# A change to a kernel

A Trainium2 kernel in Tile. Each change is traced through the code before it is run; then its result is given, and at the end why.

## The inputs

From the reference program:

~~~python
D_MODEL = 1024
BATCH = 1
SEQ = 256
DEPTH = 1
MEM_LEN = 256
HEAD_DIM = 64
LRU_WIDTH = D_MODEL // 2
LRU_BLOCKS = 8
LRU_BLOCK_W = LRU_WIDTH // LRU_BLOCKS
CONV_W = 4
LRU_C = 8.0
MOBA_HEADS = 4
MOBA_WIDTH = MOBA_HEADS * HEAD_DIM
MOBA_BLOCK = 256
MOBA_TOPK = 3
Q_CHUNK = 128
MEM_HEADS = 4
MEM_WIDTH = MEM_HEADS * HEAD_DIM
MIX_WIDTH = LRU_WIDTH + MOBA_WIDTH + MEM_WIDTH
IN_WIDTH = 2 * LRU_WIDTH + 3 * MOBA_WIDTH + MEM_WIDTH
D_FF = ((8 * D_MODEL // 3 + 127) // 128) * 128
NORM_EPS = 1e-6
kernel_name = "hymba_rglru_moba_memxattn_macaron"
_drawn_inputs = setup_inputs
def setup_inputs(seed: int = 0) -> dict:
    key = jax.random.key(seed)
    ks = jax.random.split(key, 24)
    def normal(k, shape, scale):
        return jax.random.normal(k, shape, jnp.float32) * scale
    def gain(k, n):
        return 1.0 + 0.02 * jax.random.normal(k, (DEPTH, n), jnp.float32)
    u = jax.random.uniform(ks[12], (DEPTH, LRU_WIDTH), jnp.float32, minval=0.9, maxval=0.999)
    a0 = u ** (1.0 / LRU_C)
    lam = jnp.log(a0) - jnp.log1p(-a0)
    return {
        "x": normal(ks[0], (BATCH, SEQ, D_MODEL), 1.0),
        "mem": normal(ks[1], (BATCH, MEM_LEN, D_MODEL), 1.0),
        "ffn1_norm": gain(ks[2], D_MODEL),
        "ffn1_w_in": normal(ks[3], (DEPTH, D_MODEL, 2 * D_FF), D_MODEL ** -0.5),
        "ffn1_w_out": normal(ks[4], (DEPTH, D_FF, D_MODEL), D_FF ** -0.5),
        "mix_norm": gain(ks[5], D_MODEL),
        "mem_norm": gain(ks[6], D_MODEL),
        "w_in": normal(ks[7], (DEPTH, D_MODEL, IN_WIDTH), D_MODEL ** -0.5),
        "lru_conv_w": normal(ks[8], (DEPTH, CONV_W, LRU_WIDTH), CONV_W ** -0.5),
        "lru_conv_b": normal(ks[9], (DEPTH, LRU_WIDTH), 0.01),
        "lru_a_w": normal(ks[10], (DEPTH, LRU_BLOCKS, LRU_BLOCK_W, LRU_BLOCK_W), LRU_BLOCK_W ** -0.5),
        "lru_a_b": normal(ks[11], (DEPTH, LRU_BLOCKS, LRU_BLOCK_W), 0.01),
        "lru_x_w": normal(ks[13], (DEPTH, LRU_BLOCKS, LRU_BLOCK_W, LRU_BLOCK_W), LRU_BLOCK_W ** -0.5),
        "lru_x_b": normal(ks[14], (DEPTH, LRU_BLOCKS, LRU_BLOCK_W), 0.01),
        "lru_lambda": lam,
        "moba_q_norm": gain(ks[15], HEAD_DIM),
        "moba_k_norm": gain(ks[16], HEAD_DIM),
        "mem_w_kv": normal(ks[17], (DEPTH, D_MODEL, 2 * MEM_WIDTH), D_MODEL ** -0.5),
        "mem_q_norm": gain(ks[18], HEAD_DIM),
        "mem_k_norm": gain(ks[19], HEAD_DIM),
        "w_out": normal(ks[20], (DEPTH, MIX_WIDTH, D_MODEL), MIX_WIDTH ** -0.5),
        "ffn2_norm": gain(ks[21], D_MODEL),
        "ffn2_w_in": normal(ks[22], (DEPTH, D_MODEL, 2 * D_FF), D_MODEL ** -0.5),
        "ffn2_w_out": normal(ks[23], (DEPTH, D_FF, D_MODEL), D_FF ** -0.5),
    }
def setup_inputs(seed=0):
    import zlib
    import numpy as np
    out = dict(_drawn_inputs(seed))
    spreads = {}
    factors = {'ffn1_norm': 6.277,
     'mix_norm': 6.405,
     'mem_norm': 8.0,
     'lru_conv_b': 9.424,
     'lru_a_b': 64.0,
     'lru_x_b': 55.219,
     'moba_q_norm': 8.0,
     'moba_k_norm': 8.0,
     'mem_q_norm': 8.0,
     'mem_k_norm': 8.0,
     'ffn2_norm': 21.656}
    for name, (base, spread) in spreads.items():
        noise = np.random.default_rng([zlib.crc32(name.encode()), seed]).standard_normal(out[name].shape)
        drawn = base * np.exp(spread * noise) if base else spread * noise
        out[name] = __import__('jax').numpy.asarray(drawn.astype(out[name].dtype))
    for name, factor in factors.items():
        out[name] = (out[name] * factor).astype(out[name].dtype)
    return out
~~~

## The kernel

This version passes the check below.

~~~python
from contextlib import ExitStack, contextmanager
import concourse.bass as bass
import concourse.tile as tile
from concourse import mybir
from concourse._compat import with_exitstack
from concourse.masks import make_identity
F32 = mybir.dt.float32
F32R = mybir.dt.float32r
I32 = mybir.dt.int32
AF = mybir.ActivationFunctionType
OP = mybir.AluOpType
AX = mybir.AxisListType
P = 128
D = 1024
SEQ = 256
NT = SEQ // P
KT = D // P
DFF = 2816
FC = 256
NFC = DFF // FC
HD = 64
NH = 4
LRU = 512
CT = LRU // P
EPS = 1e-6
NEG = -1e30
RAW_BUFS = 3
HOOKS = (0, 6, 9)
HL_BUFS = 7
AHEAD = 3
POOL = ((0, 1), (), (), ())
PLAN = dict(mk0=7, mkT0=7, mk1=6, mkT1=5, lxT0=8, lxT1=9, conv0=8, conv1=8, conv2=9, conv3=9, gate_a=10, gate_x=10,
            lru0=13, lru1=14, lru2=15, lru3=15, lru4=18, lru5=19, qkT0=11, qkT1=11, moba_s0=11, moba_s1=11, moba_y=17,
            cT0=15, cT1=15, mem_s0=15, mem_s1=15, mem_y=17, out0=21, out1=21)
WIDE = (0, 0, 0, 0, 0)
ORDER = (0, 2, 1, 3)
GELU_C = 0.7978845608028654
GELU_K = 0.044715
@with_exitstack
def hymba_layer(ctx, tc, x, mem, ffn1_norm, ffn1_w_in, ffn1_w_out, mix_norm, mem_norm, w_in,
                lru_conv_w, lru_conv_b, lru_a_w, lru_a_b, lru_x_w, lru_x_b, lru_lambda,
                moba_q_norm, moba_k_norm, mem_w_kv, mem_q_norm, mem_k_norm, w_out,
                ffn2_norm, ffn2_w_in, ffn2_w_out, out):
    nc = tc.nc
    pool = lambda name, bufs=1, **kw: ctx.enter_context(tc.tile_pool(name=name, bufs=bufs, **kw))
    cst = pool("cst")
    rawp = pool("raw", RAW_BUFS)
    hlp = pool("hl", HL_BUFS)
    resp = pool("res", 4)
    xtp = pool("xt", 1)
    cm = pool("cm", 2)
    big = pool("big", 6)
    sm = pool("sm", 4)
    ps_h = pool("ps_h", 2, space=bass.MemoryType.PSUM)
    ps_t = pool("ps_t", 2, space=bass.MemoryType.PSUM)
    ps_o = pool("ps_o", 4, space=bass.MemoryType.PSUM)
    mm = nc.tensor.matmul
    x2d = x.rearrange("b s d -> (b s) d")
    mem2d = mem.rearrange("b s d -> (b s) d")
    out2d = out.rearrange("b s d -> (b s) d")
    @contextmanager
    def in_order():
        traced = nc.cur_bb.bb.instructions
        at = len(traced)
        yield
        last = {}
        for i in traced[at:]:
            if i.engine in last:
                tc.add_manual_dep(i, last[i.engine], mybir.DependencyInfo(
                    mybir.DependencyClass.NoSync, mybir.DependencyReason.DATA), reason="in_order")
            last[i.engine] = i.name
    now, marks, tasks = [0], {}, []
    def at(name, fn, *args):
        step = marks["kv"] + PLAN[name]
        if step <= now[0]:
            fn(*args)
        else:
            tasks.append((step, fn, args))
    def run_tasks():
        for task in sorted((t for t in tasks if t[0] <= now[0]), key=lambda t: t[0]):
            tasks.remove(task)
            task[1](*task[2])
    class Unit:
        def __init__(self, tiles, loads):
            self.tiles, self.loads, self.raw = tiles, loads, None
        def load(self, part=None):
            if self.raw is None:
                self.raw = rawp.tile([P, 2048], F32, name="raw")
                self.todo = self.loads(self.raw)
            n = len(self.todo) if part is None else part
            for dst, src in self.todo[:n]:
                nc.sync.dma_start(dst, src)
            self.todo = self.todo[n:]
        def halve(self, i, ways=1, pool_ways=()):
            raw = self.raw[:, i * 1024:(i + 1) * 1024]
            hi = hlp.tile([P, 1024], F32R, name="whi")
            lo = hlp.tile([P, 1024], F32R, name="wlo")
            for w in range(ways):
                s = slice(w * 1024 // ways, (w + 1) * 1024 // ways)
                nc.scalar.activation(hi[:, s], raw[:, s], AF.Copy)
                sub = nc.gpsimd.tensor_sub if w in pool_ways else nc.vector.tensor_sub
                sub(lo[:, s], raw[:, s], hi[:, s].bitcast(F32))
                k = self.tiles // 2
                yield hi.rearrange("p (k n) -> p k n", k=k), lo.rearrange("p (k n) -> p k n", k=k)
    def finish(steps):
        for u in steps:
            pass
        return u
    def in_unit(w, c0s, width, k0, single=False):
        wv = w[0].rearrange("(k p) n -> p k n", p=P)
        def loads(raw):
            v = raw.rearrange("p (k s w) -> p k s w", k=4, w=width)
            if single:
                wide = wv.rearrange("p k (s n) -> p k s n", s=len(c0s))[:, :, :, c0s[0]:c0s[0] + width]
                return [(v[:, k], wide[:, k0 + k]) for k in range(4)]
            return [(v[:, :, s], wv[:, k0:k0 + 4, c0:c0 + width]) for s, c0 in enumerate(c0s)]
        return Unit(4, loads)
    def out_unit(w, r0):
        wv = w[0, r0:r0 + 2 * P, :].rearrange("(k p) n -> p k n", p=P)
        return Unit(2, lambda raw: [(raw.rearrange("p (k n) -> p k n", k=2), wv)])
    def split(dh, dl, src):
        nc.scalar.activation(dh, src, AF.Copy)
        nc.vector.tensor_sub(dl, src, dh.bitcast(F32))
    def rsqrt(ss, n, count, out):
        v = sm.tile([P, n], F32, name="var", tag="var")
        nc.gpsimd.tensor_scalar(v, ss, 1.0 / count, EPS, op0=OP.mult, op1=OP.add)
        nc.gpsimd.tensor_tensor(out, v, mhalf[:, :n], op=OP.pow)
    def row_scale(a, name):
        scr = cm.tile([P, D], mybir.dt.bfloat16, name="scr", tag="scr", bufs=1)
        ss = sm.tile([P, 1], F32, name="ss", tag="ss")
        nc.scalar.activation(scr, a, AF.Square, accum_out=ss)
        keep = sm.tile([P, 1], F32, name=name, tag="keep", bufs=16)
        rsqrt(ss, 1, D, keep)
        return keep
    def transposed(a, g, t, pre, src_pool=None):
        return finish(transposed_steps(a, g, t, pre, src_pool))
    def transposed_steps(a, g, t, pre, src_pool=None):
        pl = src_pool or xtp
        h = pl.tile([P, KT, P], F32R, name=f"{pre}h{t}", tag=f"xh{t}" if src_pool is None else "big")
        l = pl.tile([P, KT, P], F32R, name=f"{pre}l{t}", tag=f"xl{t}" if src_pool is None else "big")
        ps, ss = [], []
        for b in range(2):
            p = ps_t.tile([P, 4, P], F32, name="tp", tag="tp")
            ps.append(p)
            for k in range(4):
                nc.tensor.transpose(p[:, k, :], a[:, (4 * b + k) * P:(4 * b + k + 1) * P], ident)
            yield h, l
        for b in range(2):
            s = cm.tile([P, 4, P], F32, name="xg", tag="xg")
            ss.append(s)
            nc.vector.tensor_mul(s, ps[b], g[:, 4 * b:4 * b + 4, None].to_broadcast([P, 4, P]))
            yield h, l
        for b in range(2):
            nc.scalar.activation(h[:, 4 * b:4 * b + 4, :], ss[b], AF.Copy)
            yield h, l
        for b in range(2):
            ks = slice(4 * b, 4 * b + 4)
            nc.vector.tensor_sub(l[:, ks, :], ss[b], h[:, ks, :].bitcast(F32))
            yield h, l
    stream = []
    def project(units, xT, use, wide=False):
        hs = {}
        high, low = ((0, 0),), ((0, 1), (1, 0))
        def part(q):
            def go(u, ts=range(NT), parts=high + low):
                for t in ts:
                    if t not in hs:
                        hs[t] = (ps_o if wide else ps_h).tile([P, 512], F32, name="h", tag="o" if wide else "h")
                    x = xT()[t]
                    for k in range(2):
                        for i, j in parts:
                            mm(hs[t], lhsT=x[i][:, 2 * q + k, :], rhs=u[j][:, k, :],
                               start=q == k == i == j == 0, stop=q == 3 and k == 1 and i == 1)
                    if q == 3:
                        use(t, hs[t])
            return go
        for q in range(4):
            stream.append((units[q // 2], q % 2, part(q)))
    def ffn(xT, rs, w1, w2, first, done, hooks={}):
        st = {}
        def begin():
            st["cx"] = ExitStack()
            st["ff"] = st["cx"].enter_context(tc.tile_pool(name="ff", bufs=2))
            st["rh"], st["rr"] = [], []
            for t in range(NT):
                a = sm.tile([P, 1], F32, name="rh", tag="keep", bufs=16)
                nc.vector.tensor_scalar(a, rs[t], 0.5, None, op0=OP.mult)
                b = sm.tile([P, 1], F32, name="rr", tag="keep", bufs=16)
                nc.vector.tensor_mul(b, a, rs[t])
                st["rh"].append(a)
                st["rr"].append(b)
            st["o"] = [[None, None], [None, None]]
        def use(c):
            def go(t, h):
                if c == 0 and t == 0:
                    begin()
                ff = st["ff"]
                th = ff.tile([P, FC], F32, name="th", tag="th")
                nc.scalar.activation(th, h[:, :FC], AF.Tanh, scale=st["rh"][t])
                s1 = ff.tile([P, FC], F32, name="s1", tag="s1")
                nc.vector.scalar_tensor_tensor(s1, th, 1.0, h[:, :FC], op0=OP.add, op1=OP.mult)
                g = ff.tile([P, FC], F32, name="g", tag="g", bufs=3)
                nc.vector.scalar_tensor_tensor(g, h[:, FC:], st["rr"][t], s1, op0=OP.mult, op1=OP.mult)
                st["g", c, t] = g
                if c == 0 and t == 1:
                    turn(0)
            return go
        def turn(c):
            ff = st["ff"]
            p = ps_t.tile([P, 2, NT, P], F32, name="tp", tag="tp")
            for t in range(NT):
                for k in range(2):
                    nc.tensor.transpose(p[:, k, t, :], st["g", c, t][:, k * P:(k + 1) * P], ident)
            gh = ff.tile([P, 2, NT, P], F32R, name="gh", tag="gh")
            gl = ff.tile([P, 2, NT, P], F32R, name="gl", tag="gl")
            split(gh, gl, p)
            st["gT", c] = gh, gl
        def rows(c, k, t, hfs, u):
            gh, gl = st["gT", c]
            for hf in hfs:
                if c == k == 0:
                    st["o"][t][hf] = ps_o.tile([P, 512], F32, name="o", tag="o")
            for g, parts in ((gh, (0, 1)), (gl, (0,))):
                for hf in hfs:
                    for j in parts:
                        mm(st["o"][t][hf], lhsT=g[:, k, t, :], rhs=u[j][:, 0, hf * 512:(hf + 1) * 512],
                           start=c == k == 0 and g is gh and j == 0, stop=c == NFC - 1 and k == 1 and g is gl)
        def second(c, k):
            def go(u):
                if c < NFC - 1:
                    for t in range(NT):
                        rows(c, k, t, (0, 1), u)
                    if k == (c < NFC - 2):
                        turn(c + 1)
                    if k == 1:
                        hooks.get(c, lambda: None)()
                elif k == 0:
                    st["u"] = u
                else:
                    for t in range(NT):
                        for hf in range(2):
                            rows(c, 0, t, (hf,), st["u"])
                            rows(c, 1, t, (hf,), u)
                        done(t, st["o"][t])
                    st["cx"].close()
            return go
        for c in range(NFC):
            units = [in_unit(w1, (c * FC, DFF + c * FC), FC, k0, first and c == 0) for k0 in (0, 4)]
            project(units, xT, use(c), c == 1)
            if c > 0:
                unit = out_unit(w2, (c - 1) * FC)
                stream.extend((unit, k, second(c - 1, k)) for k in range(2))
        unit = out_unit(w2, (NFC - 1) * FC)
        stream.extend((unit, k, second(NFC - 1, k)) for k in range(2))
    ident = cst.tile([P, P], F32, name="ident")
    make_identity(nc, ident)
    mhalf = cst.tile([P, 2 * NH], F32, name="mhalf")
    nc.gpsimd.memset(mhalf, -0.5)
    gr = cst.tile([KT, P], F32, name="g1r")
    xs, xT, r1 = [], [None, None], [None, None]
    def load_x(t):
        a = resp.tile([P, D], F32, name=f"x{t}", tag="res")
        for q in range(2):
            nc.sync.dma_start(a[:, q * 512:(q + 1) * 512], x2d[t * P:(t + 1) * P, q * 512:(q + 1) * 512])
        xs.append(a)
    def rows_T(rows, n, name):
        p = ps_t.tile([P, n], F32, name="tp", tag="tp")
        nc.tensor.transpose(p, rows, ident[:n, :n])
        c = cst.tile([P, n], F32, name=name)
        nc.vector.tensor_copy(c, p)
        return c
    cols = {}
    def later(fn, *args):
        last = {i.engine: i for i in nc.cur_bb.bb.instructions}
        with ExitStack() as st:
            for e in (mybir.EngineType.SP, mybir.EngineType.Pool):
                st.enter_context(tc.issue_after(last[e]))
            fn(*args)
    def parameters():
        srcs = (("g2", mix_norm.rearrange("o (k p) -> (o k) p", p=P), KT),
                ("gm", mem_norm.rearrange("o (k p) -> (o k) p", p=P), KT),
                ("g3", ffn2_norm.rearrange("o (k p) -> (o k) p", p=P), KT),
                ("lam", lru_lambda.rearrange("o (k p) -> (o k) p", p=P), CT),
                ("cb", lru_conv_b.rearrange("o (k p) -> (o k) p", p=P), CT),
                ("cw", lru_conv_w.rearrange("o j (k p) -> (o j k) p", p=P), 4 * CT),
                ("ba", lru_a_b.rearrange("o (c s) d -> (o c) (s d)", s=2), CT),
                ("bx", lru_x_b.rearrange("o (c s) d -> (o c) (s d)", s=2), CT),
                ("nq", moba_q_norm, 1), ("nk", moba_k_norm, 1), ("nmq", mem_q_norm, 1), ("nmk", mem_k_norm, 1))
        n = sum(s[2] for s in srcs)
        rows = cst.tile([n, P], F32, name="prm")
        at = 0
        for name, src, k in srcs:
            if k > 1:
                nc.sync.dma_start(rows[at:at + k, :], src)
            else:
                for i in range(2):
                    nc.sync.dma_start(rows[at:at + 1, i * HD:(i + 1) * HD], src)
            cols[name] = slice(at, at + k)
            at += k
        pt = rows_T(rows, n, "prmT")
        for name in cols:
            cols[name] = pt[:, cols[name]]
        for name, w in (("wa", lru_a_w), ("wx", lru_x_w)):
            wt = cst.tile([P, CT, P], F32, name=name)
            nc.gpsimd.memset(wt, 0.0)
            for i in range(2):
                nc.sync.dma_start(wt[i * HD:(i + 1) * HD, :, i * HD:(i + 1) * HD],
                                    w[0].rearrange("(c s) i o -> s i c o", s=2)[i])
            cols[name] = wt
        for name in ("ba", "bx"):
            h = cst.tile([P, CT], F32, name=name + "h")
            nc.vector.tensor_scalar(h, cols[name], 0.5, None, op0=OP.mult)
            cols[name + "h"] = h
        for name, q, k in (("gb", "nq", "nk"), ("gc", "nmq", "nmk")):
            h = cst.tile([P, 1], F32, name=name)
            nc.vector.scalar_tensor_tensor(h, cols[q], 0.125, cols[k], op0=OP.mult, op1=OP.mult)
            cols[name] = h
        lam = cols["lam"]
        t0 = cst.tile([P, CT], F32, name="sp0")
        nc.scalar.activation(t0, lam, AF.Abs)
        e0 = cst.tile([P, CT], F32, name="sp1")
        nc.scalar.activation(e0, t0, AF.Exp, scale=-1.0)
        d0 = cst.tile([P, CT], F32, name="sp2")
        nc.vector.tensor_scalar(d0, e0, 2.0, None, op0=OP.add)
        nc.vector.reciprocal(d0, d0)
        y0 = cst.tile([P, CT], F32, name="sp3")
        nc.vector.tensor_mul(y0, e0, d0)
        y2 = cst.tile([P, CT], F32, name="sp4")
        nc.vector.tensor_mul(y2, y0, y0)
        acc = cst.tile([P, CT], F32, name="sp5")
        nc.vector.tensor_scalar(acc, y2, 1.0 / 17, None, op0=OP.mult)
        for m in (15, 13, 11, 9, 7, 5, 3):
            nc.vector.scalar_tensor_tensor(acc, acc, 1.0 / m, y2, op0=OP.add, op1=OP.mult)
        nc.vector.scalar_tensor_tensor(acc, acc, 1.0, y0, op0=OP.add, op1=OP.mult)
        nl = cst.tile([P, CT], F32, name="sp6")
        nc.vector.tensor_scalar(nl, lam, -1.0, 0.0, op0=OP.mult, op1=OP.max)
        sp2 = cst.tile([P, CT], F32, name="sp7")
        nc.vector.scalar_tensor_tensor(sp2, acc, 2.0, nl, op0=OP.mult, op1=OP.add)
        spm4 = cst.tile([P, CT], F32, name="sp8")
        nc.vector.tensor_scalar(spm4, sp2, -4.0, None, op0=OP.mult)
        nc.vector.tensor_scalar(sp2, sp2, 2.0, None, op0=OP.mult)
        cols["sp2"], cols["spm4"] = sp2, spm4
        dist = cm.tile([P, P], F32, name="dist", tag="xg")
        nc.gpsimd.iota(dist, pattern=[[-1, P]], base=0, channel_multiplier=1, allow_small_or_imprecise_dtypes=True)
        b_diag = cst.tile([P, NH, P], F32, name="b_diag")
        b_low = cst.tile([P, NH, P], F32, name="b_low")
        for i, h in enumerate(ORDER):
            slope = 2.0 ** (-8.0 * (h + 1) / NH)
            nc.gpsimd.tensor_scalar(b_low[:, i, :], dist, -slope, -slope * P, op0=OP.mult, op1=OP.add)
            nc.gpsimd.tensor_scalar(b_diag[:, i, :], dist, -slope, None, op0=OP.mult)
            nc.gpsimd.affine_select(out=b_diag[:, i, :], in_=b_diag[:, i, :], compare_op=OP.is_ge, fill=NEG,
                                    base=0, pattern=[[-1, P]], channel_multiplier=1)
        cols["b_diag"], cols["b_low"] = b_diag, b_low
    x1, xT1, r2 = [None, None], [None, None], [None, None]
    def after1(t, o):
        x1[t] = resp.tile([P, D], F32, name=f"xb{t}", tag="res")
        for hf in range(2):
            cs = slice(hf * 512, (hf + 1) * 512)
            nc.vector.scalar_tensor_tensor(x1[t][:, cs], o[hf], 0.5, xs[t][:, cs], op0=OP.mult, op1=OP.add)
        xT1[t] = transposed(x1[t], cols["g2"], t, "b")
        r2[t] = row_scale(x1[t], f"r2_{t}")
    mT, rm = [None, None], [None, None]
    def memory(t):
        a = resp.tile([P, D], F32, name=f"mem{t}", tag="res")
        nc.sync.dma_start(a, mem2d[t * P:(t + 1) * P, :])
        mT[t] = transposed(a, cols["gm"], t, "m", big)
        rm[t] = row_scale(a, f"rm_{t}")
    ffn(lambda: xT, r1, ffn1_w_in, ffn1_w_out, True, after1,
        {HOOKS[0]: lambda: later(parameters), HOOKS[1]: lambda: later(memory, 0), HOOKS[2]: lambda: later(memory, 1)})
    mix = ExitStack()
    L = {}
    def heads_T(name, src, n, dsts):
        wk = L["wk"]
        s3 = src.rearrange("p (h d) -> p h d", d=HD)
        sq = wk.tile([P, n, HD], F32, name="hsq", tag=f"hsq{n}")
        nc.scalar.activation(sq, s3, AF.Square)
        ss = sm.tile([P, n], F32, name="hss", tag="hss")
        nc.vector.tensor_reduce(ss, sq, axis=AX.X, op=OP.add)
        r = sm.tile([P, n], F32, name="hr", tag="hr")
        rsqrt(ss, n, HD, r)
        nc.vector.tensor_mul(sq, s3, r[:, :, None].to_broadcast([P, n, HD]))
        at(name, turn_heads, sq.rearrange("p h d -> p (h d)"), n, dsts)
    def turn_heads(qf, n, dsts):
        p = ps_t.tile([P, n // 2, P], F32, name="tp", tag="tp")
        for j in range(n // 2):
            nc.tensor.transpose(p[:, j, :], qf[:, j * P:(j + 1) * P], ident)
        for i, (dst, gain) in enumerate(dsts):
            if gain is None:
                nc.scalar.activation(dst, p[:, 2 * i:2 * i + 2, :], AF.Copy)
            else:
                nc.scalar.activation(dst, p[:, 2 * i:2 * i + 2, :], AF.Copy, scale=gain[:, 0:1])
    def evac(h, r, name, tag="ev", bufs=3):
        e = L["wk"].tile([P, 512], F32, name=name, tag=tag, bufs=bufs)
        nc.scalar.activation(e, h, AF.Copy, scale=r)
        return e
    def use_kv(t, h):
        if t == 0:
            L["wk"] = mix.enter_context(tc.tile_pool(name="mx", bufs=2))
            L["mkT"] = L["wk"].tile([P, 2, SEQ], F32, name="mkT", tag="mkT", bufs=1)
            L["mv"] = []
        e = evac(h, rm[t], f"mkv{t}", tag="mkv", bufs=2)
        at(f"mk{t}", heads_T, f"mkT{t}", e[:, :256], NH, [(L["mkT"][:, :, t * P:(t + 1) * P], None)])
        L["mv"].append(e[:, 256:])
    marks["kv"] = len(stream)
    project([in_unit(mem_w_kv, (0,), 512, k0) for k0 in (0, 4)], lambda: mT, use_kv, wide=WIDE[0])
    def mix_in(c0, use, wide):
        project([in_unit(w_in, (c0,), 512, k0) for k0 in (0, 4)], lambda: xT1, use, wide=wide)
    def use_x(t, h):
        if t == 0:
            xc = L["xc"] = big.tile([P, CT, 3 + SEQ], F32, name="xc", tag="xc", bufs=1)
            nc.gpsimd.memset(xc[:, :, 0:3], 0.0)
        e = evac(h, r2[t], f"lx{t}")
        at(f"lxT{t}", turn_x, t, e)
    def turn_x(t, e):
        xc = L["xc"]
        p = ps_t.tile([P, CT, P], F32, name="tp", tag="tp")
        for c in range(CT):
            nc.tensor.transpose(p[:, c, :], e[:, c * P:(c + 1) * P], ident)
        nc.scalar.activation(xc[:, :, 3 + t * P:3 + (t + 1) * P], p, AF.Copy)
        if t == 1:
            for c in range(CT):
                at(f"conv{c}", conv, c)
            at("gate_a", gates, "a")
            at("gate_x", gates, "x")
    def conv(c):
        xc, cw, cb = L["xc"], cols["cw"], cols["cb"]
        if c == 0:
            L["xb"] = big.tile([P, CT, SEQ], F32, name="xb", tag="big")
        xb = L["xb"][:, c, :]
        nc.vector.tensor_scalar(xb, xc[:, c, 3:3 + SEQ], cw[:, 3 * CT + c:3 * CT + c + 1], cb[:, c:c + 1],
                                op0=OP.mult, op1=OP.add)
        for j in (2, 1, 0):
            nc.vector.scalar_tensor_tensor(xb, xc[:, c, j:j + SEQ], cw[:, j * CT + c:j * CT + c + 1], xb,
                                           op0=OP.mult, op1=OP.add)
    def gates(name):
        xb = L["xb"]
        if name == "a":
            L["er"] = big.tile([P, CT, SEQ], F32, name="er", tag="big")
        g = L["t" + name] = big.tile([P, CT, SEQ], F32, name="t" + name, tag="big")
        w, b, bh = cols["w" + name], cols["b" + name], cols["b" + name + "h"]
        for half in range(2):
            p = ps_o.tile([P, 2, SEQ], F32, name="gp", tag="o")
            for j in range(2):
                c = 2 * half + j
                mm(p[:, j, :], lhsT=w[:, c, :], rhs=xb[:, c, :], start=True, stop=True)
            for j in range(2):
                c = 2 * half + j
                nc.scalar.activation(g[:, c, :], p[:, j, :], AF.Tanh, scale=0.5, bias=bh[:, c:c + 1])
                if name == "a":
                    nc.vector.tensor_scalar(L["er"][:, c, :], p[:, j, :], b[:, c:c + 1], 0.0, op0=OP.add, op1=OP.min)
        if name == "x":
            for n, fn in enumerate((rate, decay, decay2, drive, drive2, scan)):
                at(f"lru{n}", fn)
    def rate():
        er, ta = L["er"], L["ta"]
        nc.scalar.activation(er, er, AF.Exp)
        nc.scalar.activation(ta, ta, AF.Abs)
        nc.vector.scalar_tensor_tensor(ta, ta, 1.0, er, op0=OP.add, op1=OP.mult)
    def decay():
        ta = L["ta"]
        th = L["th"] = big.tile([P, CT, SEQ], F32, name="lth", tag="big")
        for c in range(CT):
            nc.scalar.activation(th[:, c, :], ta[:, c, :], AF.Tanh, scale=cols["sp2"][:, c:c + 1])
        for c in range(CT):
            nc.scalar.activation(ta[:, c, :], ta[:, c, :], AF.Exp, scale=cols["spm4"][:, c:c + 1])
    def decay2():
        ea, th = L["ta"], L["th"]
        m = L["m"] = big.tile([P, CT, SEQ], F32, name="lm", tag="big")
        nc.vector.tensor_scalar(ea, ea, 1.0, None, op0=OP.add)
        nc.vector.scalar_tensor_tensor(m, th, 1.0, ea, op0=OP.add, op1=OP.mult)
        nc.vector.scalar_tensor_tensor(m, m, 4.0, ea, op0=OP.subtract, op1=OP.mult)
    def drive():
        ea, th, m, tx = L["ta"], L["th"], L["m"], L["tx"]
        nc.vector.tensor_scalar(ea, m, -0.5, -1.0, op0=OP.mult, op1=OP.add)
        nc.scalar.activation(th, th, AF.Sqrt)
        nc.vector.scalar_tensor_tensor(tx, tx, 1.0, L["xb"], op0=OP.add, op1=OP.mult)
    def drive2():
        th, m, tx = L["th"], L["m"], L["tx"]
        nc.vector.scalar_tensor_tensor(m, m, -0.25, th, op0=OP.mult, op1=OP.mult)
        nc.vector.memset(m[:, :, 0:1], 0.5)
        nc.vector.tensor_mul(m, m, tx)
    def scan():
        hl = L["hl"] = L["xc"][:, :, 3:]
        for c in range(CT):
            nc.vector.tensor_tensor_scan(hl[:, c, :], L["ta"][:, c, :], L["m"][:, c, :], 0.0, op0=OP.mult, op1=OP.add)
    mix_in(0, use_x, WIDE[1])
    def softmax_rows(s, w, from_psum):
        nm = sm.tile([P, NH], F32, name="nm", tag="nm")
        sums = sm.tile([P, NH], F32, name="sums", tag="sums")
        if from_psum:
            pr = L["wk"].tile([P, NH, w], F32, name="pr", tag="pr", bufs=3)
            for j in range(2):
                nc.vector.tensor_reduce(nm[:, 2 * j:2 * j + 2], s[j], axis=AX.X, op=OP.max, negate=True)
        else:
            pr = s
            nc.vector.tensor_reduce(nm, s, axis=AX.X, op=OP.max, negate=True)
        for h in range(NH):
            i = s[h // 2][:, h % 2, :] if from_psum else s[:, h, :]
            nc.scalar.activation(pr[:, h, :], i, AF.Exp, bias=nm[:, h:h + 1], accum_out=sums[:, h:h + 1])
        rs = sm.tile([P, NH], F32, name="rsum", tag="rsum", bufs=8)
        nc.vector.reciprocal(rs, sums)
        return pr, rs
    def moba_scores(t):
        w = (t + 1) * P
        pr = L["wk"].tile([P, NH, w], F32, name="pr", tag="pr", bufs=3)
        for i in range(2):
            s = ps_o.tile([P, 2, w], F32, name="s", tag="o")
            rows = slice(i * HD, (i + 1) * HD)
            for j in range(2):
                mm(s[:, j, :], lhsT=L["qT"][rows, j, t * P:(t + 1) * P], rhs=L["kT"][rows, j, :w], start=True, stop=True)
            hs = slice(2 * i, 2 * i + 2)
            if t:
                nc.vector.tensor_add(pr[:, hs, :P], s[:, :, :P], cols["b_low"][:, hs, :])
            nc.vector.tensor_add(pr[:, hs, t * P:], s[:, :, t * P:], cols["b_diag"][:, hs, :])
        L["pb"].append(softmax_rows(pr, w, False))
    def mem_scores(t):
        ss = []
        for i in range(2):
            s = ps_o.tile([P, 2, SEQ], F32, name="s", tag="o")
            rows = slice(i * HD, (i + 1) * HD)
            for j in range(2):
                mm(s[:, j, :], lhsT=L["cT"][rows, j, t * P:(t + 1) * P], rhs=L["mkT"][rows, j, :], start=True, stop=True)
            ss.append(s)
        L["pc"].append(softmax_rows(ss, SEQ, True))
    def attend(pr, v, causal, name):
        pr, v = L[pr], L[v]
        wk = L["wk"]
        ys = [ps_o.tile([P, NH, HD], F32, name="y", tag="o") for _ in range(NT)]
        for x in range(NH):
            h = ORDER[x]
            p = ps_t.tile([P, NT, NT, P], F32, name="tp", tag="tp")
            for t in range(NT):
                for k in range(t + 1 if causal else NT):
                    nc.tensor.transpose(p[:, t, k, :], pr[t][0][:, x, k * P:(k + 1) * P], ident)
            pT = wk.tile([P, NT, NT, P], F32, name="pT", tag="pT")
            if causal:
                nc.scalar.activation(pT[:, 0, 0, :], p[:, 0, 0, :], AF.Copy)
                nc.scalar.activation(pT[:, 1], p[:, 1], AF.Copy)
            else:
                nc.scalar.activation(pT, p, AF.Copy)
            for t in range(NT):
                n = t + 1 if causal else NT
                for k in range(n):
                    mm(ys[t][:, x, :], lhsT=pT[:, t, k, :], rhs=v[k][:, h * HD:(h + 1) * HD], start=k == 0, stop=k == n - 1)
        yy = big.tile([P, 2, 2, SEQ], F32R, name=name, tag="big")
        yh, yl = yy[:, 0], yy[:, 1]
        p = ps_t.tile([P, 2, SEQ], F32, name="tp", tag="tp")
        for t in range(NT):
            y = wk.tile([P, 2, 2, HD], F32, name="yn", tag=f"hsq{NH}")
            nc.vector.tensor_mul(y.rearrange("p j i d -> p i j d"), ys[t].rearrange("p (i j) d -> p i j d", i=2),
                                 pr[t][1].rearrange("p (i j) -> p i j", i=2)[:, :, :, None].to_broadcast([P, 2, 2, HD]))
            for j in range(2):
                nc.tensor.transpose(p[:, j, t * P:(t + 1) * P], y[:, j].rearrange("p i d -> p (i d)"), ident)
        split(yh, yl, p)
        L[name] = yh, yl
    def use_qk(t, h):
        if t == 0:
            L["qT"] = L["wk"].tile([P, 2, SEQ], F32, name="qT", tag="qT", bufs=1)
            L["kT"] = L["wk"].tile([P, 2, SEQ], F32, name="kT", tag="kT", bufs=1)
            L["pb"] = []
        e = evac(h, r2[t], f"qk{t}")
        ts_ = slice(t * P, (t + 1) * P)
        heads_T(f"qkT{t}", e, 2 * NH, [(L["qT"][:, :, ts_], cols["gb"]), (L["kT"][:, :, ts_], None)])
        at(f"moba_s{t}", moba_scores, t)
    mix_in(2 * LRU, use_qk, WIDE[2])
    def use_vc(t, h):
        if t == 0:
            L["cT"] = L["wk"].tile([P, 2, SEQ], F32, name="cT", tag="cT", bufs=1)
            L["v"], L["pc"] = [], []
        e = evac(h, r2[t], f"vc{t}", tag="vc", bufs=2)
        L["v"].append(e[:, :256])
        heads_T(f"cT{t}", e[:, 256:], NH, [(L["cT"][:, :, t * P:(t + 1) * P], cols["gc"])])
        at(f"mem_s{t}", mem_scores, t)
        if t == 1:
            at("moba_y", attend, "pb", "v", True, "yb")
            at("mem_y", attend, "pc", "mv", False, "yc")
    mix_in(2 * LRU + 512, use_vc, WIDE[3])
    def use_g(t, h):
        wk = L["wk"]
        if t == 0:
            L["gy"] = []
        e = evac(h, r2[t], f"lg{t}", tag="lg", bufs=2)
        sq = wk.tile([P, LRU], F32, name="gsq", tag="ev", bufs=3)
        nc.scalar.activation(sq, h, AF.Square, scale=r2[t])
        nc.vector.scalar_tensor_tensor(sq, sq, 1.0 / GELU_K, e, op0=OP.add, op1=OP.mult)
        nc.scalar.activation(sq, sq, AF.Tanh, scale=GELU_C * GELU_K)
        nc.vector.scalar_tensor_tensor(e, sq, 1.0, e, op0=OP.add, op1=OP.mult)
        L["gy"].append(e)
        if t == 1:
            at("out0", lru_out, 0)
            at("out1", lru_out, 1)
    def lru_out(t):
        if t == 0:
            L["ya"] = [big.tile([P, CT, SEQ], F32R, name=f"ya{i}", tag="big") for i in range(2)]
        ts_ = slice(t * P, (t + 1) * P)
        p = ps_t.tile([P, CT, P], F32, name="tp", tag="tp")
        for c in range(CT):
            nc.tensor.transpose(p[:, c, :], L["gy"][t][:, c * P:(c + 1) * P], ident)
        ya = L["wk"].tile([P, CT, P], F32, name="ya", tag="ev", bufs=3)
        nc.vector.scalar_tensor_tensor(ya, p, 0.5, L["hl"][:, :, ts_], op0=OP.mult, op1=OP.mult)
        split(L["ya"][0][:, :, ts_], L["ya"][1][:, :, ts_], ya)
    mix_in(LRU, use_g, WIDE[4])
    x2, xT2, r3 = [None, None], [None, None], [None, None]
    def out_rows(y, k, t, hfs, u, first, last):
        for i, parts in ((0, (0, 1)), (1, (0,))):
            for hf in hfs:
                for j in parts:
                    mm(L["o"][t][hf], lhsT=y[i][:, k, t * P:(t + 1) * P], rhs=u[j][:, 0, hf * 512:(hf + 1) * 512],
                       start=first and i == j == 0, stop=last and i == 1)
    def out_att(name, k, first):
        def go(u):
            if first and k == 0:
                L["o"] = [[ps_o.tile([P, 512], F32, name="o", tag="o") for _ in range(2)] for _ in range(NT)]
            for t in range(NT):
                out_rows(L[name], k, t, (0, 1), u, first and k == 0, False)
        return go
    held = []
    def out_lru(k):
        def go(u):
            held.append(u)
            if k < 3:
                return
            for t in range(NT):
                x2[t] = resp.tile([P, D], F32, name=f"xd{t}", tag="res")
                for hf in range(2):
                    for i in range(4):
                        out_rows(L["ya"], i, t, (hf,), held[i], False, i == 3)
                    cs = slice(hf * 512, (hf + 1) * 512)
                    nc.vector.tensor_add(x2[t][:, cs], L["o"][t][hf], x1[t][:, cs])
                xT2[t] = transposed(x2[t], cols["g3"], t, "c")
                r3[t] = row_scale(x2[t], f"r3_{t}")
            mix.close()
        return go
    for r0, fns in ((512, [out_att("yb", k, True) for k in range(2)]), (768, [out_att("yc", k, False) for k in range(2)]),
                    (0, [out_lru(0), out_lru(1)]), (256, [out_lru(2), out_lru(3)])):
        unit = out_unit(w_out, r0)
        stream.extend((unit, k, fn) for k, fn in enumerate(fns))
    def after2(t, o):
        for hf in range(2):
            y = big.tile([P, 512], F32, name="fin", tag="big")
            cs = slice(hf * 512, (hf + 1) * 512)
            nc.vector.scalar_tensor_tensor(y, o[hf], 0.5, x2[t][:, cs], op0=OP.mult, op1=OP.add)
            nc.sync.dma_start(out2d[t * P:(t + 1) * P, cs], y)
    ffn(lambda: xT2, r3, ffn2_w_in, ffn2_w_out, False, after2)
    order = []
    for u, _, _ in stream:
        if u not in order:
            order.append(u)
    loaded = [0]
    def load_ahead(i):
        done = order.index(stream[i][0]) if i < len(stream) else len(order)
        while loaded[0] < min(len(order), done + RAW_BUFS):
            order[loaded[0]].load()
            loaded[0] += 1
    def start():
        load_x(0)
        nc.sync.dma_start(gr, ffn1_norm.rearrange("o (k p) -> (o k) p", p=P))
        order[0].load(2)
        load_x(1)
        order[0].load()
        order[1].load()
        loaded[0] = 2
        load_ahead(0)
        step = lambda g, n: [next(g) for _ in range(n)][-1]
        halves = [stream[i][0].halve(stream[i][1], 2, POOL[i]) for i in range(4)]
        go = [stream[i][2] for i in range(4)]
        early = cst.tile([P, 1], F32, name="early")
        nc.vector.memset(early, 0.0)
        nc.scalar.activation(early, early, AF.Tanh)
        g1 = rows_T(gr, KT, "g1")
        x0 = transposed_steps(xs[0], g1, 0, "a")
        x1_ = transposed_steps(xs[1], g1, 1, "a")
        us = [step(halves[0], 2)]
        xT[0] = step(x0, 5)
        go[0](us[0], (0,), ((0, 0),))
        step(x0, 3)
        step(x1_, 2)
        go[0](us[0], (0,), ((0, 1), (1, 0)))
        us.append(step(halves[1], 2))
        xT[1] = step(x1_, 2)
        go[1](us[1], (0,))
        step(x1_, 4)
        go[0](us[0], (1,))
        go[1](us[1], (1,))
        for i in (2, 3):
            us.append(step(halves[i], 2))
        go[2](us[2])
        for t in range(NT):
            r1[t] = row_scale(xs[t], f"r1_{t}")
        go[3](us[3])
        return us
    with in_order():
        ready = start()
    for i, (_, _, consume) in enumerate(stream):
        while len(ready) < min(len(stream), i + 1 + AHEAD):
            u, half, _ = stream[len(ready)]
            ready.append(finish(u.halve(half)))
            load_ahead(len(ready))
        now[0] = i
        if i > 3:
            consume(ready[i])
        run_tasks()
        ready[i] = None
_INS = ["x", "mem", "ffn1_norm", "ffn1_w_in", "ffn1_w_out", "mix_norm", "mem_norm", "w_in",
        "lru_conv_w", "lru_conv_b", "lru_a_w", "lru_a_b", "lru_x_w", "lru_x_b", "lru_lambda",
        "moba_q_norm", "moba_k_norm", "mem_w_kv", "mem_q_norm", "mem_k_norm", "w_out",
        "ffn2_norm", "ffn2_w_in", "ffn2_w_out"]
_OUT = ((1, SEQ, D), "float32")
def kernel(**inputs):
    import numpy as np
    import concourse.bacc as bacc
    from concourse.bass_utils import run_bass_kernel_spmd
    nc = bacc.Bacc("TRN2", target_bir_lowering=False, num_devices=1)
    arrays, args = {}, []
    for name in _INS:
        a = np.ascontiguousarray(inputs[name])
        arrays[f"in_{name}"] = a
        args.append(nc.dram_tensor(f"in_{name}", a.shape, mybir.dt.from_np(a.dtype), kind="ExternalInput").ap())
    o = nc.dram_tensor("out_0", _OUT[0], mybir.dt.from_np(np.dtype(_OUT[1])), kind="ExternalOutput").ap()
    with tile.TileContext(nc) as tc:
        hymba_layer(tc, *args, o)
    r = run_bass_kernel_spmd(nc, [arrays], core_ids=[0])
    return r.results[0]["out_0"]
~~~

## The check

Each version is built for the chip and then run in the instruction-level simulator with its race detector on. The run must end, and the outputs must be finite and agree with the reference within bounds. A version can fail by a data race, a semaphore race, a deadlock, NaN or inf, wrong values, a read of memory that it has not written, or a refusal by the build. The simulator fills memory that was never written with NaN and refuses most reads of bytes that still belong to an earlier tile. Tile gives a tile its slot at its first write; tiles of one tag take their slots in the order in which the code first writes them, while other ready work may be reordered; a deadlock over slots is found when the kernel is built.

## Change 1, to the kernel above

~~~diff
--- before.py
+++ after.py
@@ -30,8 +30,8 @@
 AHEAD = 3
 POOL = ((0, 1), (), (), ())
 PLAN = dict(mk0=7, mkT0=7, mk1=6, mkT1=5, lxT0=8, lxT1=9, conv0=8, conv1=8, conv2=9, conv3=9, gate_a=10, gate_x=10,
-            lru0=13, lru1=14, lru2=15, lru3=15, lru4=18, lru5=19, qkT0=11, qkT1=11, moba_s0=11, moba_s1=11, moba_y=17,
-            cT0=15, cT1=15, mem_s0=15, mem_s1=15, mem_y=17, out0=21, out1=21)
+            lru0=12, lru1=13, lru2=14, lru3=15, lru4=16, lru5=18, qkT0=13, qkT1=13, moba_s0=13, moba_s1=14, moba_y=18,
+            cT0=18, cT1=18, mem_s0=19, mem_s1=20, mem_y=23, out0=21, out1=21)
 WIDE = (0, 0, 0, 0, 0)
 ORDER = (0, 2, 1, 3)
 GELU_C = 0.7978845608028654
@@ -516,7 +516,7 @@
     def mem_scores(t):
         ss = []
         for i in range(2):
-            s = ps_o.tile([P, 2, SEQ], F32, name="s", tag="o")
+            s = ps_h.tile([P, 2, SEQ], F32, name="s", tag="h")
             rows = slice(i * HD, (i + 1) * HD)
             for j in range(2):
                 mm(s[:, j, :], lhsT=L["cT"][rows, j, t * P:(t + 1) * P], rhs=L["mkT"][rows, j, :], start=True, stop=True)
@@ -525,7 +525,7 @@
     def attend(pr, v, causal, name):
         pr, v = L[pr], L[v]
         wk = L["wk"]
-        ys = [ps_o.tile([P, NH, HD], F32, name="y", tag="o") for _ in range(NT)]
+        ys = [(ps_o if causal else ps_h).tile([P, NH, HD], F32, name="y", tag="o" if causal else "h") for _ in range(NT)]
         for x in range(NH):
             h = ORDER[x]
             p = ps_t.tile([P, NT, NT, P], F32, name="tp", tag="tp")
@@ -615,24 +615,30 @@
                 out_rows(L[name], k, t, (0, 1), u, first and k == 0, False)
         return go
     held = []
-    def out_lru(k):
+    def out_first(k):
+        def go(u):
+            for t in range(NT):
+                out_rows(L["ya"], k, t, (0, 1), u, False, False)
+        return go
+    def out_last(k):
         def go(u):
             held.append(u)
             if k < 3:
                 return
+            parts = [("ya", 2), ("ya", 3), ("yc", 0), ("yc", 1)]
             for t in range(NT):
                 x2[t] = resp.tile([P, D], F32, name=f"xd{t}", tag="res")
                 for hf in range(2):
-                    for i in range(4):
-                        out_rows(L["ya"], i, t, (hf,), held[i], False, i == 3)
+                    for i, (y, n) in enumerate(parts):
+                        out_rows(L[y], n, t, (hf,), held[i], False, i == 3)
                     cs = slice(hf * 512, (hf + 1) * 512)
                     nc.vector.tensor_add(x2[t][:, cs], L["o"][t][hf], x1[t][:, cs])
                 xT2[t] = transposed(x2[t], cols["g3"], t, "c")
                 r3[t] = row_scale(x2[t], f"r3_{t}")
             mix.close()
         return go
-    for r0, fns in ((512, [out_att("yb", k, True) for k in range(2)]), (768, [out_att("yc", k, False) for k in range(2)]),
-                    (0, [out_lru(0), out_lru(1)]), (256, [out_lru(2), out_lru(3)])):
+    for r0, fns in ((512, [out_att("yb", k, True) for k in range(2)]), (0, [out_first(0), out_first(1)]),
+                    (256, [out_last(0), out_last(1)]), (768, [out_last(2), out_last(3)])):
         unit = out_unit(w_out, r0)
         stream.extend((unit, k, fn) for k, fn in enumerate(fns))
     def after2(t, o):
~~~

### Trace

1. The diff, hunk by hunk.
 - `PLAN`: new steps for `lru0..5`, `qkT*`, `moba_*`, `cT*` and `mem_*`. This shifts the first writes of tags `big`, `pr`, `hsq4`, `o` and `tp`.
 - `mem_scores`: score tiles `[P, 2, SEQ]` move from `ps_o` tag `o` (4 banks) to `ps_h` tag `h` (2 banks).
 - `attend`: the non-causal `ys` pair moves to `ps_h` tag `h`; the causal pair stays in `o`.
 - `out_lru` becomes `out_first` (consumes at once) and `out_last` (holds four weight halves). The pieces ya 2, ya 3, yc 0, yc 1 now come last.
 - The `w_out` order becomes row offsets 512, 0, 256, 768.

2. Stream indices. `ffn` appends 11 × 4 + 10 × 2 + 2 = 66 entries, so `marks["kv"]` is 66. Relative to it, kv is 0–3, x is 4–7, qk is 8–11, vc is 12–15 and g is 16–19. Then yb is 20–21, `out_first` 22–23 and `out_last` 24–27, and ffn2 begins at 28. A `use` runs when q == 3, at 3, 7, 11, 15 and 19. `consume(ready[i])` precedes `run_tasks()`, so a task at step s is written after the consumer at s.

3. Is any task read before it is written under the new `PLAN`?
 - lru: `gates("x")` at 10 registers the six functions. They run at 12, 13, 14, 15, 16 and 18 in the order rate, decay, decay2, drive, drive2, scan. `lru_out` at 21 reads `L["hl"]`, set at 18.
 - qk: `use_qk` at 11 registers qkT0, moba_s0, qkT1, moba_s1 in that order. The sort is by step only and is stable, so 13 runs qkT0, moba_s0, qkT1. With t = 0, `moba_scores` reads `L["kT"][rows, j, :w]` with w = 128, which qkT0 filled. moba_s1 at 14 follows qkT1.
 - vc: `use_vc` at 15 registers cT0, mem_s0, cT1, mem_s1, moba_y, mem_y. Step 18 runs lru5, cT0, cT1, moba_y; then mem_s0 runs at 19, mem_s1 at 20 and mem_y at 23.
 - `L["yb"]` (18) precedes its read at 20. `L["ya"]` (21, after consumer 21) precedes `out_first` at 22. `L["yc"]` (23) precedes its read at 27. Every read has its writer earlier in the code.

4. Tag `hsq4`, two slots. Can the delayed cT turn block the `yn` tiles? First writes are mk1 (6), mk0 (7), cT0 and cT1 (15), two `yn` of moba_y (18), two `yn` of mem_y (23). The cT pair fills both slots from 15 to 18. `turn_heads` for cT0 and cT1 is their last reader, and it is written before `attend("pb", ...)` at 18 by the insertion order in step 3. Neither turn depends on moba_y, so the slots free themselves. `hsq8` has exactly two tiles, qk0 and qk1, for its two slots.

5. Tag `pr`, three slots for four tiles. moba_s0 and moba_s1 take two; mem_s0 takes the third at 19; mem_s1 needs a fourth at 20. Both moba tiles are last read in moba_y at 18, so a slot comes free without any later instruction. Previously mem_s1 was written before moba_y; the new order is the easier one.

6. Tag `big`, six slots. The first writes are four mem halves, xb, ta, er, tx, th, m, yb, ya0, ya1, yc, and in ffn2's `after2` four `fin` tiles. The mem halves end with kv at 3. er ends at rate (12), xb at drive (15), th and tx at drive2 (16), ta and m at scan (18). When m is written, xb, ta, tx, th and m are live: five. yb at 18 takes a freed slot. From 23, ya0, ya1 and yc are three live tiles. No wait points forward. In `ev` (three slots), lx ends by 9, qk's evacuations are last read by `heads_T` at 11, and the gsq and `ya` tiles follow from 19.

7. Tag `h`, two banks. A score tile is 2 × 256 × 4 = 2048 bytes, one bank; `ys` is 1024 bytes within one bank. g's two tiles are first written at 16 and last read in `use_g` at 19, by `evac` and the Square. mem_s0 then takes both, and its last readers are the reduce and the four Exps in `softmax_rows`. mem_s1 takes both at 20, mem_y both at 23, and ffn2's first projection both at 28. Could a projection hold an `h` tile across one of these? vc's pair is 12–15 and g's is 16–19; nothing between 20 and 27 projects. The intervals do not overlap.

8. Row tiles. `rows = slice(i * HD, (i + 1) * HD)` puts i = 0 and i = 1 in different row groups. The Trainium skill's PSUM page reports that TensorE writes from different row tiles into one bank collide. Here each i has its own tile, and two live tiles never share a bank. Reuse of a bank by mem_s1 waits for VectorE and ScalarE readers of the earlier matmuls, which closes the overlap between rounds as well.

9. Tag `o`, four banks. `L["o"]` takes all four at 20 and holds them until the adds at 27. Who else asks for `o` in between? mem_s1 (20) and mem_y (23) would have, and both now use `h`. moba_y's pair is read by `tensor_mul` at 18. `lru_out` uses `tp`. ffn2's wide chunk comes after 28. The two moved pools are thus exactly what keeps this from a circular slot wait.

10. Accumulation over `L["o"]`. Only yb k = 0 has `start=first and i == j == 0`, once for each of the four banks. `out_first` passes False, False, and `out_last` sets `last` only for piece 3, whose final matmul is the i == 1 pass. The PSUM page makes a first-flag matmul clear a whole bank's written bits; no second start reaches these four banks. In `ys`, starts for successive x follow completed groups in other columns, so cleared bits harm no open sum.

11. Weights against rows. `out_unit(w_out, 0)` gives rows 0–255 for ya 0, 1; 256 gives ya 2, 3; 768 gives yc 0, 1. `held[0..3]` collects 24–27 in that order, and `parts` matches it. `y[i][:, k, ...]` on yc has k in 0..1, within `yy[:, 0]` of `[P, 2, SEQ]`. The loop variable i in `out_last` does not leak into `out_rows`.

12. `whi`/`wlo`, seven slots. At i = 27 `ready` reaches index 30, so 24..30 are live: four held and three ahead, seven in total. Index 23 was used in `out_first` at 23, so its slot is free for 30. Index 31 is requested at i = 28, after the held matmuls. The count fits exactly.

13. Pool lifetime and space. `mix.close()` comes at 27, after mem_y (23), and ffn2's `begin` opens `ff` at 31. No new SBUF tile appears, and PSUM stays 2 + 2 + 4 = 8 banks. TensorE writes and ScalarE/VectorE reads of the moved tiles are legal on any bank.

14. Forecast. No place led to a failure. The riskiest new access is mem_y's `ys` in `h` while `L["o"]` holds every `o` bank; it is closed by `(ps_o if causal else ps_h)` and by no projection running between 20 and 27. The summation order changes only fp32 rounding. The version should pass.

Verdict before the run: it passes the check (chance of passing: 93 in 100).

### Result

The version passed the check. It also gave the right result on a Trainium2 chip.

## Why change 1 passed

A near version deadlocked:

~~~text
DeadlockException: Deadlock detected!
Tile s_2503 (needed by I-2504, InstMatmult from kernel.py::522) is waiting for a slot of tag 'o' of pool 'ps_o' (bufs=4); all of that tag's slots are held by o_2487, o_2488, o_2489, o_2490.
Tile tp_2615 (needed by I-2616, InstMatmult from kernel.py::534) is waiting for a slot of tag 'tp' (without tag= or offset=, a tile's tag is its name) of pool 'ps_t' (bufs=2); all of that tag's slots are held by tp_2593, tp_2604.
[cut]
~~~

From that version to this one:

~~~diff
--- before.py
+++ after.py
@@ -517,5 +517,5 @@
         ss = []
         for i in range(2):
-            s = ps_o.tile([P, 2, SEQ], F32, name="s", tag="o")
+            s = ps_h.tile([P, 2, SEQ], F32, name="s", tag="h")
             rows = slice(i * HD, (i + 1) * HD)
             for j in range(2):
@@ -526,5 +526,5 @@
         pr, v = L[pr], L[v]
         wk = L["wk"]
-        ys = [ps_o.tile([P, NH, HD], F32, name="y", tag="o") for _ in range(NT)]
+        ys = [(ps_o if causal else ps_h).tile([P, NH, HD], F32, name="y", tag="o" if causal else "h") for _ in range(NT)]
         for x in range(NH):
             h = ORDER[x]
~~~

The easiest place to break is PSUM tag `o`, with four banks. At relative step 20 `out_att("yb", 0, True)` writes all four `L["o"]` tiles. They are held until `nc.vector.tensor_add(x2[t][:, cs], L["o"][t][hf], ...)` at 27, which needs piece `("yc", 1)`. `yc` comes from mem_y at 23, which needs mem_s1 at 20, a task traced after that step's consumer. With `s` and the non-causal `ys` in `o`, mem_s1 would wait for banks that only its own result can release.

The near version shows this: `s_2503` waits for tag `o`, held by `o_2487` to `o_2490`. `s` is the tile of `mem_scores`, and the four `o` tiles are, likely, `L["o"]`. The `tp_2615` line is likely a consequence, in `attend`.

Here `ps_h.tile(..., tag="h")` and `(ps_o if causal else ps_h)` take both users out of `o`. Tag `h` is idle then: g's projection ends at 19 and ffn2's starts at 28.

The original kernel kept `s` and `ys` in `o` safely because mem_s ran at 15 and mem_y at 17, before step 20.

The rule comes from the code and the message: a slot held until a result exists cannot be needed to produce that result.

The trace in hindsight. The forecast was right, by the right cause. Step 9 decided it: it named mem_s1 (20) and mem_y (23) as the two users of `o` while `L["o"]` is held, and the near version's message names an `s` tile. Step 7 supplies the other half, that `h` is free at 19, 20 and 23. Step 1 only overcounts, since `lru3` stays at 15 in both plans. Step 14 puts mem_y's `ys` first in risk; the message shows the `s` tile of `mem_scores` met first, which step 9 had also listed. The pass settles the doubts over slots of `hsq4`, `pr`, `big` and `whi` (seven of seven) for this build, and the chip run gave the right result as well.

To carry over. When a change moves work later than the point where long-lived accumulators take every slot of a PSUM tag, list each tile of that tag written before their release, and check that the release does not depend on any of them.
